# Layered transformer trunk with four mixing branches, gated merge and MLP

A Trainium2 kernel in raw Bass, and a series of changes to it. Each change is traced through the code, then its result is given.

Each layer runs as five engine programs inside one `nc.Block()`, ordered by named semaphores whose awaited counts mostly come from `nth`. Weight chunks land by DMA in halves in `raw`; the scalar engine copies them to `w_hi`, the vector engine subtracts to get `w_lo`, and the PE forms each product with them from three matmuls, with `chunk_used` freeing a ring of four chunks. Between chunks, `side_step` and `side_after` carry the attention, spatial-mixing and latent-attention branches. The buffer `gate_th` is shared: its part `th1` holds `d_in`, `w_uq` and `w_ukv` until the gates of branch 1 take the same bytes. Gpsimd computes the inverse RMS values, masks `w_s` and adds gated units into `merged`.

## The inputs

The reference program's inputs, by name, type and shape:

~~~text
x: float32 [1, 256, 1024]
g_pre_mix: float32 [2, 1024]
w_in: float32 [2, 1024, 6496]
a_ln_g: float32 [2, 256]
a_ln_b: float32 [2, 256]
a_w_s: float32 [2, 4, 128, 128]
a_b_s: float32 [2, 4, 128]
c_w_conv: float32 [2, 3, 256]
d_q_norm_g: float32 [2, 192]
d_w_uq: float32 [2, 192, 4, 96]
d_kv_norm_g: float32 [2, 128]
d_w_ukv: float32 [2, 128, 4, 128]
w_branch: float32 [2, 4, 256, 1024]
w_out: float32 [2, 1024, 1024]
g_post_mix: float32 [2, 1024]
g_pre_mlp: float32 [2, 1024]
w_mlp_in: float32 [2, 1024, 4096]
w_mlp_out: float32 [2, 4096, 1024]
g_post_mlp: float32 [2, 1024]
~~~

## The kernel

This version passes the check below. Parts that the changes do not touch are left out, as marked.

~~~python
from contextlib import ExitStack
import concourse.bass as bass
from concourse import mybir
F32 = mybir.dt.float32
F32R = mybir.dt.float32r
ALU = mybir.AluOpType
ACT = mybir.ActivationFunctionType
P = 128
NORM_EPS = 1e-6
LN_EPS = 1e-5
GELU_CUBE = 0.044715
GELU_SCALE = 0.7978845608028654
B_ROT = 16
D_NOPE, D_ROPE, D_V = 64, 32, 64
Q_LORA, KV_LORA = 192, 128
MASKED = -3.0e38
def hybrid_trunk(nc: bass.Bass, x_in: bass.AP, g_pre_mix: bass.AP, w_in: bass.AP, a_ln_g: bass.AP,
                 a_ln_b: bass.AP, a_w_s: bass.AP, a_b_s: bass.AP, c_w_conv: bass.AP,
                 d_q_norm_g: bass.AP, d_w_uq: bass.AP, d_kv_norm_g: bass.AP, d_w_ukv: bass.AP,
                 w_branch: bass.AP, w_out: bass.AP, g_post_mix: bass.AP, g_pre_mlp: bass.AP,
                 w_mlp_in: bass.AP, w_mlp_out: bass.AP, g_post_mlp: bass.AP,
                 rope_tables: bass.AP, out: bass.AP):
    L, D, _ = w_in.shape
    S = x_in.shape[1]
    T = S // P
    KT = D // P
    MIX = w_branch.shape[2]
    FT = MIX // P
    NB = w_branch.shape[1]
    HEADS, HD = MIX // 64, 64
    FF = w_mlp_in.shape[2]
    A_GROUPS = a_w_s.shape[1]
    D_IN = Q_LORA + KV_LORA + D_ROPE
    QK = D_NOPE + D_ROPE
    assert (T, KT, FT, NB, HEADS, A_GROUPS) == (2, 8, 2, 4, 4, 4)
    COL_AV, COL_C, COL_D = MIX, 5 * MIX, 8 * MIX
    COL_GATE = COL_D + D_IN
    CHUNK = 2048
    FFC = CHUNK // KT
    STEPS = FF // FFC
    C_D, C_FEAT, C_GATE, C_BRANCH, C_OUT, C_MLP = 4, 8, 12, 28, 32, 36
    CHUNKS = C_MLP + 2 * STEPS
    C_IN2, C_LOOP = C_MLP + 2, C_MLP + 4
    RAW, RING = 4, 4
    HALVES = 2 * CHUNKS
    assert CHUNKS % RING == 0 and STEPS % 2 == 0
    CONSTS = 9
    with ExitStack() as ctx:
        def sb(name, shape, dt=F32):
            return ctx.enter_context(nc.sbuf_tensor(name, shape, dt))[:]
        def sem(name):
            return ctx.enter_context(nc.semaphore(name))
        psum = ctx.enter_context(nc.psum_tensor("banks", [P, 8, 512], F32))[:]
        raw = sb("raw", [P, RAW, CHUNK // 2])
        w_hi = sb("w_hi", [P, RING, CHUNK], F32R)
        w_lo = sb("w_lo", [P, RING, CHUNK], F32R)
        x = sb("x", [P, T, D])
        xT_hi = sb("xT_hi", [P, KT, S], F32R)
        xT_lo = sb("xT_lo", [P, KT, S], F32R)
        brT_hi = sb("brT_hi", [P, NB * FT, S], F32R)
        brT_lo = sb("brT_lo", [P, NB * FT, S], F32R)
        gain_pre = sb("gain_pre", [P, D])
        gain_post = sb("gain_post", [P, D])
        proj = sb("proj", [P, T, 4 * MIX])
        hidden_rows = proj
        rows = sb("rows", [P, T * D])
        xn = rows.rearrange("p (t d) -> p t d", t=T)
        merged = rows.rearrange("p (j n) -> p j n", j=4)
        qD = rows[:, 0:T * HEADS * QK].rearrange("p (t h e) -> p t h e", t=T, h=HEADS)
        kD = rows[:, T * HEADS * QK:2 * T * HEADS * QK].rearrange("p (t h e) -> p t h e", t=T, h=HEADS)
        rope_tmp = rows[:, 2 * T * HEADS * QK:2 * T * HEADS * QK + 512].rearrange("p (a n) -> p a n", a=4)
        hidden_sq = rows[:, 0:512]
        hidden_relu = rows[:, 512:1536].rearrange("p (b n) -> p b n", b=2)
        gate_th = sb("gate_th", [P, NB * 2 * KT * P])
        gate_v = gate_th.rearrange("p (i j n) -> p i j n", i=NB, j=4)
        th1 = gate_th[:, 2048:4096]
        th2 = gate_th[:, 4096:6144]
        th3 = gate_th[:, 6144:8192]
        d_in = th1[:, 0:T * D_IN].rearrange("p (t n) -> p t n", t=T)
        w_uq = th1[:, 704:704 + 2 * HEADS * QK].rearrange("p (k n) -> p k n", k=2)
        w_ukv = th1[:, 1472:1472 + HEADS * (D_NOPE + D_V)]
        w_s = th2[:, 0:512].rearrange("p (g s) -> p g s", g=A_GROUPS)
        w_sT = th2[:, 512:1024].rearrange("p (g t) -> p g t", g=A_GROUPS)
        ln_g = th2[:, 1024:1280]
        ln_b = th2[:, 1280:1536]
        u2 = th2[:, 1536:2048]
        z = th3[:, 0:FT * (S + 2)].rearrange("p (f n) -> p f n", f=FT)
        conv = th3[:, 516:1028].rearrange("p (f n) -> p f n", f=FT)
        u_tmp = th3[:, 1028:1540]
        a_out = u_tmp
        av2 = sb("av2", [P, T, MIX])
        av_tmp = sb("av_tmp", [P, T, MIX])
        vD = sb("vD", [P, T, HEADS * D_V])
        qTB = sb("qTB", [P, FT, S])
        kTB = sb("kTB", [P, FT, S])
        qTD = sb("qTD", [P, HEADS, S])
        kTD = sb("kTD", [P, HEADS, S])
        cqT = qTD[:, 0:2, :]
        ckvT = qTD[:, 2, :]
        probs = sb("probs", [P, 2, 3 * P])
        probsT = sb("probsT", [P, 2, 3 * P])
        bias_s = sb("bias_s", [P, FT, P])
        vec_rows = sb("vec_rows", [9, P])
        vec_cols = sb("vec_cols", [P, 9])
        tables = sb("tables", [P, T, 2 * (B_ROT // 2 + D_ROPE // 2)])
        ident = sb("ident", [P, P])
        causal = sb("causal", [P, 2 * P])
        minus_half = sb("minus_half", [P, 4])
        norm_eps = sb("norm_eps", [P, 4])
        ln_eps = sb("ln_eps", [P, T])
        ss = sb("ss", [P, 2 * T, 2])
        ms = sb("ms", [P, 2 * T, 2])
        rstd = sb("rstd", [P, 4])
        ssD = sb("ssD", [P, 2, T])
        msD = sb("msD", [P, 2, T])
        rstdD = sb("rstdD", [P, 2, T])
        ln_stats = sb("ln_stats", [P, T, 6])
        ln_mv = sb("ln_mv", [P, T, 2])
        ln_ms = sb("ln_ms", [P, T])
        ln_rstd = sb("ln_rstd", [P, T])
        neg_max = sb("neg_max", [P, 2, T])
        row_sum = sb("row_sum", [P, 2, T, HEADS])
        inv_sum = sb("inv_sum", [P, 2, T, HEADS])
        start_mark = sb("start_mark", [P, 3])
        ones_row = sb("ones_row", [1, P])
        gain_row = gain_post[0:1, :]
        raw_landed = [sem(f"raw_landed{s}") for s in range(RAW)]
        hi_ready = sem("hi_ready")
        lo_ready = sem("lo_ready")
        chunk_used = sem("chunk_used")
        x_landed = [sem(f"x_landed{i}") for i in range(2 * T)]
        tables_landed = sem("tables_landed")
# ... lines 133 to 149 left out
        vec_psum = sem("vec_psum")
        ws_masked = sem("ws_masked")
        wsT_psum = sem("wsT_psum")
        vec_copied = sem("vec_copied")
# ... lines 154 to 208 left out
        unit_gated = sem("unit_gated")
        unit_added = sem("unit_added")
        merged_ready = sem("merged_ready")
        mergedT_psum = sem("mergedT_psum")
# ... lines 213 to 223 left out
        wait_passed = sem("wait_passed")
        latent_padded = sem("latent_padded")
        w_uq_padded = sem("w_uq_padded")
        SQUARES = [(0, "x", 0, 0)]
        for l in range(L):
            SQUARES += [(l, "x", 0, 1), (l, "y", 0, 0), (l, "x", 1, 0), (l, "y", 0, 1), (l, "x", 1, 1), (l, "y", 1, 0)]
            SQUARES += [(l + 1, "x", 0, 0), (l, "y", 1, 1)] if l + 1 < L else [(l, "y", 1, 1)]
        TAIL = 3
        PROJ_ORDER = ([(g, t) for g in range(2) for t in range(T)], [(g, t) for t in range(T) for g in range(2)])
        ORDER_C, ORDER_A, ORDER_B, ORDER_D = range(4)
        UNITS = [(i, t, h) for i in range(2) for t in range(T) for h in range(2)]
        UNITS += [(i, t, h) for t in range(T) for i in range(2, NB) for h in range(2)]
        FREES_CHUNK = [UNITS.index(u) for u in ((0, 1, 1), (1, 1, 1), (2, 1, 1), (3, 1, 1))]
        UNIT_PSUM = [n for n in range(len(UNITS)) if n not in FREES_CHUNK]
# ... lines 238 to 243 left out
        PAIRS = STEPS // 2 - 2
# ... lines 245 to 250 left out
        def shape_of(c):
            if c < C_D or C_GATE <= c < C_BRANCH:
                return 4, 512
            if c < C_FEAT:
                return 2, D_IN
            if c < C_BRANCH:
                return KT, 256
            if c < C_MLP:
                return 2, D
            return (KT, FFC) if c < C_IN2 or (c % 2 == 0 and c < CHUNKS - 3) else (2, D)
        def size_of(c):
            k, n = shape_of(c)
            return k * n
        def view(buf, c):
            k, n = shape_of(c)
            return buf[:, c % RING, 0:k * n].rearrange("p (k n) -> p k n", k=k)
        def both(c):
            return view(w_hi, c), view(w_lo, c)
        def nth(l, per_layer, i):
            return l * per_layer + i + 1
        def used(l, c):
            return nth(l, CHUNKS, c) + RING
        def split_done(l, c):
            return nth(l, HALVES, 2 * c + 1) + 2 * RING
        def row_half(k, t, h):
            return 4 * k + 2 * t + h
        def hidden_slot(k):
            return 4 if k == STEPS - 1 else 2 * (k % 2)
        def columns(h):
            return slice(h * (D // 2), (h + 1) * (D // 2))
        def apart(eng):
            eng.sem_inc(wait_passed, 1)
        block = ctx.enter_context(nc.Block())
        @block.sync
        def _(sp):
# ... lines 286 to 297 left out
            for l in range(L):
# ... lines 299 to 307 left out
                side = [
                    (vec_rows[0:6, :], c_w_conv[l].rearrange("k (f p) -> (k f) p", p=P)),
                    (vec_rows[6:7, :], d_q_norm_g[l, 0:P].unsqueeze(0)),
                    (vec_rows[7:8, 0:Q_LORA - P], d_q_norm_g[l, P:Q_LORA].unsqueeze(0)),
                    (vec_rows[8:9, :], d_kv_norm_g[l].unsqueeze(0)),
                    (w_s, a_w_s[l].rearrange("g t s -> t g s")),
                    (ln_g, a_ln_g[l].partition_broadcast(P)),
                    (ln_b, a_ln_b[l].partition_broadcast(P)),
                    (w_uq[:, 0, :], d_w_uq[l, 0:P].rearrange("r h e -> r (h e)")),
                    (w_uq[0:Q_LORA - P, 1, :], d_w_uq[l, P:Q_LORA].rearrange("r h e -> r (h e)")),
                    (w_ukv, d_w_ukv[l].rearrange("r h e -> r (h e)")),
                ]
# ... lines 320 to 361 left out
        def _(act):
            def split_half(l, c, h, i=0):
                q = 2 * c + h
                act.wait_ge(raw_landed[q % RAW], 16 * (l * (HALVES // RAW) + i * (8 // RAW) + q // RAW + 1))
                if h == 0:
                    act.wait_ge(chunk_used, nth(l, CHUNKS, c + 4 * i))
                n = size_of(c) // 2
                nc.scalar.copy(w_hi[:, c % RING, h * n:(h + 1) * n], raw[:, q % RAW, 0:n]).then_inc(hi_ready, 1)
            def split(l, c, i=0):
                for h in range(2):
                    split_half(l, c, h, i)
            def x_squares(l, k, t):
                for h in range(2):
                    if k == 0:
                        act.wait_ge(x_landed[2 * t + h], 16)
                    act.wait_ge(x_updated, nth(l, 8, row_half(0, t, h)) + (4 if k == 0 else 8))
                    nc.scalar.activation(xn[:, t, columns(h)], x[:, t, columns(h)], ACT.Square,
                                         scale=float(D) ** -0.5, accum_out=ss[:, t, h:h + 1]
                                         ).then_inc(ss_ready, 1)
            def y_square(l, k, t, h):
                if t == T - 1 and h == 1:
                    act.wait_ge(chunk_used, used(l, (C_MLP if k == 0 else CHUNKS) - 1))
                else:
                    act.wait_ge(y_psum, nth(l, 6, 3 * k + 2 * t + h))
                nc.scalar.activation(xn[:, t, columns(h)], psum[:, 2 * t + h, :], ACT.Square,
                                     scale=float(D) ** -0.5, accum_out=ss[:, T + t, h:h + 1]
                                     ).then_inc(ss_ready, 1)
            def xT_evacuate(l, k, t):
                for b in range(2):
                    act.wait_ge(xT_psum, nth(l, 8, row_half(k, t, b)))
                    nc.scalar.copy(xT_hi[:, 4 * b:4 * b + 4, t * P:(t + 1) * P],
                                   psum[:, 4 + 2 * t + b, :].rearrange("p (k n) -> p k n", k=4)
                                   ).then_inc(xT_hi_ready, 1)
            def gate_tanh(l, g, t):
                if t == 0:
                    act.wait_ge(gate_psum, nth(l, 8, g))
                else:
                    act.wait_ge(chunk_used, used(l, C_GATE + 2 * g + 1))
                nc.scalar.activation(gate_v[:, g // 2, 2 * t + g % 2, :], psum[:, 6 + t, :], ACT.Tanh,
                                     scale=0.5).then_inc(gate_ready, 1)
            def merged_hi(l, t):
                for b in range(2):
                    act.wait_ge(mergedT_psum, nth(l, 4, 2 * t + b))
                    nc.scalar.activation(xT_hi[:, 4 * b:4 * b + 4, t * P:(t + 1) * P],
                                         psum[:, 2 + 2 * t + b, :].rearrange("p (k n) -> p k n", k=4),
                                         ACT.Copy, scale=0.5).then_inc(mergedT_hi_ready, 1)
            def head_exp(l, h):
                for t in range(T):
                    act.wait_ge(scores_masked, nth(l, 16, 2 * h + t))
                    part = probs[:, h % 2, 0:P] if t == 0 else probs[:, h % 2, P:3 * P]
                    nc.scalar.activation(part, part, ACT.Exp, bias=neg_max[:, h % 2, t:t + 1], scale=-1.0,
                                         accum_out=row_sum[:, h // 4, t, h % 4:h % 4 + 1]).then_inc(probs_ready, 1)
            def head_copy(l, h):
                act.wait_ge(probsT_psum, nth(l, 8, h))
                nc.scalar.copy(probsT[:, h % 2, :], psum[:, 2, 0:3 * P]).then_inc(probsT_copied, 1)
            def branch_hi(l, i, src):
                nc.scalar.copy(brT_hi[:, FT * i:FT * i + FT, :].rearrange("p f n -> p (f n)"), src
                               ).then_inc(brT_hi_ready, 1)
            def side_step(l, s):
                if C_GATE < s <= C_BRANCH and (s - C_GATE) % 2 == 0:
                    gate_tanh(l, (s - C_GATE) // 2 - 1, 0)
                if s == 4:
# ... lines 424 to 427 left out
                    act.wait_ge(proj_copied, nth(l, 4, 3))
                    nc.scalar.activation(av_tmp, proj[:, :, 0:MIX], ACT.Square).then_inc(av_squared, 1)
                if s == 6:
                    act.wait_ge(av_inner, nth(l, 1, 0))
                    nc.scalar.activation(av_tmp, av_tmp, ACT.Tanh, scale=GELU_SCALE).then_inc(av_tanh, 1)
                    for n, dst in enumerate((qTB, kTB)):
                        act.wait_ge(qkTB_psum, nth(l, 2, n))
                        nc.scalar.copy(dst.rearrange("p f n -> p (f n)"), psum[:, 6 + n, :]).then_inc(qkTB_copied, 1)
                if s == 8:
# ... lines 437 to 440 left out
                    for t in range(T):
                        for n, (a, b) in enumerate(((0, Q_LORA), (Q_LORA, Q_LORA + KV_LORA))):
                            nc.scalar.activation(psum[:, 4 + t, a:b], psum[:, 4 + t, a:b], ACT.Square,
                                                 scale=float(b - a) ** -0.5, accum_out=ssD[:, n, t:t + 1]).then_inc(ssD_ready, 1)
                if s == 10:
                    act.wait_ge(d_latentT_psum, nth(l, 1, 0))
                    act.wait_ge(vec_copied, nth(l, 1, 0))
                    nc.scalar.activation(cqT[:, 0, :], psum[:, 4, 0:S], ACT.Copy, scale=vec_cols[:, 6:7])
                    nc.scalar.activation(ckvT, psum[:, 4, S:2 * S], ACT.Copy, scale=vec_cols[:, 8:9])
                    nc.scalar.activation(cqT[0:Q_LORA - P, 1, :], psum[0:Q_LORA - P, 5, 0:S], ACT.Copy,
                                         scale=vec_cols[0:Q_LORA - P, 7:8]).then_inc(d_latentT_copied, 1)
                if s == 11:
                    for t in range(T):
# ... lines 454 to 491 left out
            def proj_copy(l, g, t):
                if t == 0:
                    act.wait_ge(proj0_psum, nth(l, 2, g))
                else:
                    act.wait_ge(chunk_used, used(l, 2 * g + 1))
                nc.scalar.copy(proj[:, t, 512 * g:512 * g + 512], psum[:, 2 * t + g, :]).then_inc(proj_copied, 1)
# ... lines 498 to 554 left out
                def hidden_copy(t):
                    if t == 0:
                        act.wait_ge(hidden0_psum, nth(l, 1, 0))
                    else:
                        act.wait_ge(chunk_used, used(l, C_MLP + 1))
                    nc.scalar.copy(hidden_rows[:, t, 0:2 * FFC], psum[:, 2 * t, :]).then_inc(hidden_copied, 1)
# ... lines 561 to 602 left out
        def _(dve):
            v = nc.vector
            def split_half(l, c, h, i=0):
                q = 2 * c + h
                dve.wait_ge(hi_ready, nth(l, HALVES, q + 8 * i))
                n = size_of(c) // 2
                cut = slice(h * n, (h + 1) * n)
                v.tensor_tensor(w_lo[:, c % RING, cut], raw[:, q % RAW, 0:n],
                                w_hi[:, c % RING, cut].bitcast(F32), ALU.subtract).then_inc(lo_ready, 1)
            def split(l, c, i=0):
                for h in range(2):
                    split_half(l, c, h, i)
# ... lines 615 to 624 left out
            def xT_evacuate(l, k, t):
                for b in range(2):
                    dve.wait_ge(xT_hi_ready, nth(l, 8, row_half(k, t, b)))
                    cut = slice(t * P, (t + 1) * P)
                    v.tensor_tensor(xT_lo[:, 4 * b:4 * b + 4, cut],
                                    psum[:, 4 + 2 * t + b, :].rearrange("p (k n) -> p k n", k=4),
                                    xT_hi[:, 4 * b:4 * b + 4, cut].bitcast(F32), ALU.subtract
                                    ).then_inc(xT_lo_ready, 1)
            def scale_y(l, k, t, h):
                dve.wait_ge(gain_post_landed, 16 * nth(l, 2, k))
                dve.wait_ge(ss_ready, 2 * SQUARES.index((l, "y", k, t)) + h + 1)
                v.tensor_tensor(xn[:, t, columns(h)], psum[:, 2 * t + h, :], gain_post[:, columns(h)], ALU.mult
                                ).then_inc(y_scaled, 1)
            def residual(l, k, t):
                dve.wait_ge(rstd_ready, SQUARES.index((l, "y", k, t)) + 1)
                for h in range(2):
                    dve.wait_ge(y_scaled, nth(l, 8, row_half(k, t, h)))
                    v.scalar_tensor_tensor(x[:, t, columns(h)], xn[:, t, columns(h)], rstd[:, T + t:T + t + 1],
                                           x[:, t, columns(h)], ALU.mult, ALU.add).then_inc(x_updated, 1)
# ... lines 644 to 647 left out
                names = "abcd"[:len(shape) - 1]
                sizes = {names[i]: shape[i + 1] for i in range(len(names) - 1)}
                tmp = [rope_tmp[:, i, 0:size].rearrange(f"p ({' '.join(names)}) -> p {' '.join(names)}", **sizes)
                       for i in range(4)]
                v.tensor_tensor(tmp[0], x1, cos, ALU.mult)
                v.tensor_tensor(tmp[1], x2, sin, ALU.mult)
                v.tensor_tensor(tmp[2], x2, cos, ALU.mult)
                v.tensor_tensor(tmp[3], x1, sin, ALU.mult).then_inc(products, 1)
                dve.wait_ge(products, nth(l, per_layer, n))
                return tmp
            def table(offset, half, shape):
                t = tables[:, :, offset:offset + half]
                return t.unsqueeze(2).broadcast_to(shape) if len(shape) == 4 else t
            def head_mask(l, h):
                scale = -(float(HD) ** -0.5 if h < 4 else float(QK) ** -0.5)
                dve.wait_ge(scores_psum, nth(l, 8, h))
                bank = psum[:, h % 2, :]
                apart(dve)
                v.tensor_tensor_reduce(probs[:, h % 2, 0:P], bank[:, 0:P], causal[:, P:2 * P], scale, 3.0e38,
                                       ALU.add, ALU.min, neg_max[:, h % 2, 0:1]).then_inc(scores_masked, 1)
                v.tensor_tensor_reduce(probs[:, h % 2, P:3 * P], bank[:, P:3 * P], causal, scale, 3.0e38,
                                       ALU.add, ALU.min, neg_max[:, h % 2, 1:2]).then_inc(scores_masked, 1)
            def head_normalise(l, h):
                dve.wait_ge(probs_ready, nth(l, 16, 2 * h + 1))
                n = h % 4
                v.reciprocal(inv_sum[:, h // 4, :, n], row_sum[:, h // 4, :, n]).then_inc(inv_sum_ready, 1)
                dve.wait_ge(inv_sum_ready, nth(l, 8, h))
                for t in range(T):
                    part = probs[:, h % 2, 0:P] if t == 0 else probs[:, h % 2, P:3 * P]
                    v.tensor_scalar(part, part, inv_sum[:, h // 4, t, n:n + 1], None, ALU.mult
                                    ).then_inc(probs_normed, 1)
            def branch_lo(l, i, order, src):
                dve.wait_ge(brT_hi_ready, nth(l, 4, order))
                flat = "p f n -> p (f n)"
                v.tensor_tensor(brT_lo[:, FT * i:FT * i + FT, :].rearrange(flat), src,
                                brT_hi[:, FT * i:FT * i + FT, :].rearrange(flat).bitcast(F32), ALU.subtract
                                ).then_inc(brT_lo_ready, 1)
            def side_step(l, s):
                if s == 4:
                    v.memset(w_uq[Q_LORA - P:P, 1, :], 0.0).then_inc(w_uq_padded, 1)
                    if l == 0:
                        v.memset(cqT[Q_LORA - P:P, 1, :], 0.0).then_inc(latent_padded, 1)
                    dve.wait_ge(proj_copied, nth(l, 4, 3))
                    qk = proj[:, :, MIX:3 * MIX].rearrange("p t (h e) -> p t h e", e=HD)
                    h = B_ROT // 2
                    shape = [P, T, 2 * HEADS, h]
                    x1, x2 = qk[:, :, :, 0:h], qk[:, :, :, h:2 * h]
                    tmp = rope(l, x1, x2, table(0, h, shape), table(h, h, shape), shape,
                               ropeB_products, 0, 1)
                    v.tensor_tensor(x1, tmp[0], tmp[1], ALU.subtract)
                    v.tensor_tensor(x2, tmp[2], tmp[3], ALU.add).then_inc(ropeB_ready, 1)
                if s == 5:
                    dve.wait_ge(av_squared, nth(l, 1, 0))
                    v.tensor_scalar(av2, av_tmp, GELU_CUBE, 1.0, ALU.mult, ALU.add).then_inc(av_poly, 1)
                    dve.wait_ge(av_poly, nth(l, 1, 0))
                    v.tensor_tensor(av_tmp, av2, proj[:, :, 0:MIX], ALU.mult).then_inc(av_inner, 1)
                if s == 6:
                    dve.wait_ge(av_tanh, nth(l, 1, 0))
                    v.scalar_tensor_tensor(av2, av_tmp, 1.0, proj[:, :, 0:MIX], ALU.add, ALU.mult
                                           ).then_inc(av_gelu, 1)
                    dve.wait_ge(av_gelu, nth(l, 1, 0))
                    for t in range(T):
                        v.bn_stats(ln_stats[:, t, :], av2[:, t, :]).then_inc(ln_stats_ready, 1)
                    dve.wait_ge(ln_stats_ready, nth(l, 2, 1))
                    apart(dve)
                    for t in range(T):
                        v.bn_aggr(ln_mv[:, t, :], ln_stats[:, t, :]).then_inc(ln_mv_ready, 1)
                if s == 7:
                    dve.wait_ge(ln_rstd_ready, nth(l, 1, 0))
                    for t in range(T):
                        v.tensor_scalar(av2[:, t, :], av2[:, t, :], ln_mv[:, t, 0:1], ln_rstd[:, t:t + 1],
                                        ALU.subtract, ALU.mult).then_inc(ln_centred, 1)
                    dve.wait_ge(ln_centred, nth(l, 2, 1))
                    dve.wait_ge(side_landed, 16 * nth(l, 14, 13))
                    wide = [P, T, MIX]
                    v.tensor_tensor(av2, av2, ln_g.unsqueeze(1).broadcast_to(wide), ALU.mult).then_inc(ln_scaled, 1)
                    dve.wait_ge(ln_scaled, nth(l, 1, 0))
                    v.tensor_tensor(av2, av2, ln_b.unsqueeze(1).broadcast_to(wide), ALU.add).then_inc(ln_ready, 1)
                if s == 7:
                    split_half(l, s + 3, 0)
                    dve.wait_ge(rstdD_ready, nth(l, 1, 0))
                    for t in range(T):
                        for n, (a, b) in enumerate(((0, Q_LORA), (Q_LORA, Q_LORA + KV_LORA))):
                            last = v.tensor_scalar(d_in[:, t, a:b], d_in[:, t, a:b], rstdD[:, n, t:t + 1], None,
                                                   ALU.mult)
# ... lines 733 to 755 left out
                if s == 12:
# ... lines 757 to 764 left out
                    dve.wait_ge(ropeD_ready, nth(l, 2, 0))
                    kr = d_in[:, :, Q_LORA + KV_LORA:D_IN]
                    tmp = rope(l, kr[:, :, 0:h], kr[:, :, h:D_ROPE], table(o, h, [P, T, h]),
                               table(o + h, h, [P, T, h]), [P, T, h], ropeD_products, 1, 2)
# ... lines 769 to 808 left out
            def add_last(l, t, h):
                dve.wait_ge(unit_gated, nth(l, 16, UNITS.index((3, t, h))))
                dve.wait_ge(unit_added, nth(l, 8, 4 + 2 * t + h))
                j = 2 * t + h
                v.tensor_tensor(merged[:, j, :], merged[:, j, :], gate_v[:, 3, j, :], ALU.add
                                ).then_inc(merged_ready, 1)
            def merged_lo(l, t):
                for b in range(2):
                    dve.wait_ge(mergedT_hi_ready, nth(l, 4, 2 * t + b))
                    cut = slice(t * P, (t + 1) * P)
                    v.scalar_tensor_tensor(xT_lo[:, 4 * b:4 * b + 4, cut],
                                           psum[:, 2 + 2 * t + b, :].rearrange("p (k n) -> p k n", k=4), 0.5,
                                           xT_hi[:, 4 * b:4 * b + 4, cut].bitcast(F32),
                                           ALU.mult, ALU.subtract).then_inc(mergedT_lo_ready, 1)
# ... lines 823 to 825 left out
            for l in range(L):
# ... lines 827 to 899 left out
                def hidden(k, i=0):
# ... lines 901 to 907 left out
                    flat = "p f n -> p (f n)"
                    half = slice(hidden_slot(k), hidden_slot(k) + 2)
                    v.tensor_tensor(brT_lo[:, half, :].rearrange(flat), hidden_sq,
                                    brT_hi[:, half, :].rearrange(flat).bitcast(F32), ALU.subtract
# ... lines 912 to 937 left out
                scale_y(l, 1, 1, 1)
                if l + 1 < L:
                    split_half(l + 1, 2, 0)
                residual(l, 1, 1)
        @block.gpsimd
        def _(pool):
            g = nc.gpsimd
            sp_tables = rope_tables.rearrange("(t p) n -> p t n", p=P)
            g.memset(ident, 0.0).then_inc(consts_ready, 1)
            g.memset(causal, 0.0).then_inc(consts_ready, 1)
            g.memset(minus_half, -0.5).then_inc(consts_ready, 1)
            g.memset(vec_rows, 0.0).then_inc(consts_ready, 1)
            g.memset(ones_row, 1.0).then_inc(consts_ready, 1)
            g.memset(norm_eps, NORM_EPS).then_inc(consts_ready, 1)
            g.memset(ln_eps, 4 * LN_EPS).then_inc(consts_ready, 1)
            pool.wait_ge(consts_ready, 7)
            g.affine_select(out=ident, in_=ident, compare_op=ALU.not_equal, fill=1.0, base=0,
                            pattern=[[-1, P]], channel_multiplier=1).then_inc(consts_ready, 1)
            g.affine_select(out=causal[:, P:2 * P], in_=causal[:, P:2 * P], compare_op=ALU.is_ge, fill=MASKED,
                            base=0, pattern=[[-1, P]], channel_multiplier=1).then_inc(consts_ready, 1)
            def inverse_rms(n):
                _, which, _, t = SQUARES[n]
                row = t if which == "x" else T + t
                pool.wait_ge(ss_ready, 2 * n + 1)
                g.tensor_tensor(ms[:, row, 0:1], ss[:, row, 0:1], norm_eps[:, 0:1], ALU.add).then_inc(ms_ready, 1)
                pool.wait_ge(ms_ready, 2 * n + 1)
                pool.wait_ge(ss_ready, 2 * n + 2)
                g.tensor_tensor(ms[:, row, 1:2], ms[:, row, 0:1], ss[:, row, 1:2], ALU.add).then_inc(ms_ready, 1)
                pool.wait_ge(ms_ready, 2 * n + 2)
                g.tensor_tensor(rstd[:, row:row + 1], ms[:, row, 1:2], minus_half[:, 0:1], ALU.pow
                                ).then_inc(rstd_ready, 1)
            pool.dma_start(tables, sp_tables).then_inc(tables_landed, 16)
            for l in range(L):
                for n in range(0 if l == 0 else 8 * l + 1, 8 * l + 2):
                    inverse_rms(n)
                pool.wait_ge(side_landed, 16 * nth(l, 14, 13))
                apart(pool)
                g.affine_select(out=w_s, in_=w_s, compare_op=ALU.is_ge, fill=0.0, base=0,
                                pattern=[[0, A_GROUPS], [-1, P]], channel_multiplier=1).then_inc(ws_masked, 1)
                pool.wait_ge(ln_mv_ready, nth(l, 2, 1))
                g.tensor_tensor(ln_ms, ln_mv[:, :, 1], ln_eps, ALU.add).then_inc(ln_ms_ready, 1)
                pool.wait_ge(ln_ms_ready, nth(l, 1, 0))
                g.tensor_tensor(ln_rstd, ln_ms, minus_half[:, 0:T], ALU.pow).then_inc(ln_rstd_ready, 1)
                pool.wait_ge(ssD_ready, nth(l, 4, 3))
                g.tensor_tensor(msD.rearrange("p n t -> p (n t)"), ssD.rearrange("p n t -> p (n t)"), norm_eps,
                                ALU.add).then_inc(msD_ready, 1)
                pool.wait_ge(msD_ready, nth(l, 1, 0))
                g.tensor_tensor(rstdD.rearrange("p n t -> p (n t)"), msD.rearrange("p n t -> p (n t)"),
                                minus_half, ALU.pow).then_inc(rstdD_ready, 1)
                for i in range(1, NB - 1):
                    for j in range(4):
                        pool.wait_ge(unit_gated, nth(l, 16, UNITS.index((i, j // 2, j % 2))))
                        if i > 1:
                            pool.wait_ge(unit_added, nth(l, 8, 4 * (i - 2) + j))
                        g.tensor_tensor(merged[:, j, :], merged[:, j, :], gate_v[:, i, j, :], ALU.add
                                        ).then_inc(unit_added, 1)
                for n in range(8 * l + 2, min(8 * l + 9, 8 * L)):
                    inverse_rms(n)
        @block.tensor
        def _(pe):
            def product(dst, lhs, rhs, first, last):
                (l_hi, l_lo), (r_hi, r_lo) = lhs, rhs
                nc.tensor.matmul(dst, l_hi, r_hi, start=first, stop=False)
                nc.tensor.matmul(dst, l_hi, r_lo, start=False, stop=False)
                return nc.tensor.matmul(dst, l_lo, r_hi, start=False, stop=last)
            def wait_chunk(l, c, i=0):
                pe.wait_ge(lo_ready, split_done(l, c + 4 * i))
            def transpose_x(l, k, t):
                for b in range(2):
                    pe.wait_ge(xn_ready, nth(l, 8, row_half(k, t, b)))
                    for j in range(4):
                        kt = 4 * b + j
                        last = nc.tensor.transpose(psum[:, 4 + 2 * t + b, j * P:(j + 1) * P],
                                                   xn[:, t, kt * P:(kt + 1) * P], ident)
                    last.then_inc(xT_psum, 1)
            def transpose_merged(l, t):
                for b in range(2):
                    pe.wait_ge(merged_ready, nth(l, 4, 2 * t + b))
                    for j in range(4):
                        last = nc.tensor.transpose(psum[:, 2 + 2 * t + b, j * P:(j + 1) * P],
                                                   merged[:, 2 * t + b, j * P:(j + 1) * P], ident)
                    last.then_inc(mergedT_psum, 1)
            def xT(kt, cut=slice(0, S)):
                return xT_hi[:, kt, cut], xT_lo[:, kt, cut]
            def tokens(t):
                return slice(t * P, (t + 1) * P)
            def feature_major(l, c, bank, f=None):
                hi, lo = both(c)
                for f in range(2) if f is None else (f,):
                    cut = slice(f * P, (f + 1) * P)
                    for kt in range(KT):
                        last = product(psum[:, bank, f * S:(f + 1) * S], (hi[:, kt, cut], lo[:, kt, cut]), xT(kt),
                                       kt == 0, kt == KT - 1)
                return last
            def keep_warm(n):
                for _ in range(n):
                    nc.tensor.transpose(psum[:, 3, 0:P], ident, ident)
            def hidden_transposes(l, t):
                pe.wait_ge(hidden_copied, nth(l, 2, t))
                for k in range(2):
                    for f in range(2):
                        last = nc.tensor.transpose(psum[:, 1 + 2 * k, f * S + t * P:f * S + (t + 1) * P],
                                                   hidden_rows[:, t, k * FFC + f * P:k * FFC + (f + 1) * P], ident)
                    if t == 1:
                        last.then_inc(hiddenT_psum, 1)
            def pair_scores(l, p):
# ... lines 1044 to 1051 left out
                for h in (2 * p, 2 * p + 1):
                    n = h % 4
                    part = slice(64 * (n % 2), 64 * (n % 2) + 64)
                    heads.append((qTB[part, n // 2, :], kTB[part, n // 2, :]) if h < 4 else
                                 (qTD[0:QK, n, :], kTD[0:QK, n, :]))
# ... lines 1057 to 1078 left out
                    for h in range(2):
                        n = 2 * f + h
                        v = (proj[:, t, 3 * MIX + HD * n:3 * MIX + HD * n + HD] if p < 2 else
                             vD[:, t, D_V * n:D_V * n + D_V])
                        last = nc.tensor.matmul(bank[64 * h:64 * h + 64, t * P:S], v, probsT[:, h, 2 * t * P:(2 + t) * P],
                                                start=t == 0, stop=t == 1)
                last.then_inc(attn_psum, 1)
            def side_after(l, c):
                if c == 3:
                    pe.wait_ge(side_landed, 16 * nth(l, 14, 13))
                    apart(pe)
                    nc.tensor.transpose(psum[:, 6, 0:9], vec_rows, ident[0:9, 0:9]).then_inc(vec_psum, 1)
                    pe.wait_ge(ws_masked, nth(l, 1, 0))
                    for g in range(A_GROUPS):
                        last = nc.tensor.transpose(psum[:, 7, g * P:(g + 1) * P], w_s[:, g, :], ident)
                    last.then_inc(wsT_psum, 1)
                if c == 5:
                    pe.wait_ge(ropeB_ready, nth(l, 1, 0))
                    pe.wait_ge(wsT_copied, nth(l, 1, 0))
                    for n in range(2):
                        for f in range(FT):
                            for t in range(T):
                                o = MIX * (1 + n) + f * P
                                last = nc.tensor.transpose(psum[:, 6 + n, f * S + t * P:f * S + (t + 1) * P],
                                                           proj[:, t, o:o + P], ident)
                        last.then_inc(qkTB_psum, 1)
                if c == 9:
                    pe.wait_ge(d_normed, nth(l, 1, 0))
                    pe.wait_ge(ssD_ready, nth(l, 4, 3))
                    for t in range(T):
                        nc.tensor.transpose(psum[:, 4, t * P:(t + 1) * P], d_in[:, t, 0:P], ident)
                        nc.tensor.transpose(psum[:, 4, S + t * P:S + (t + 1) * P],
                                            d_in[:, t, Q_LORA:Q_LORA + KV_LORA], ident)
                        last = nc.tensor.transpose(psum[0:Q_LORA - P, 5, t * P:(t + 1) * P],
                                                   d_in[:, t, P:Q_LORA], ident)
                    last.then_inc(d_latentT_psum, 1)
                if c == 10:
                    pe.wait_ge(d_latentT_copied, nth(l, 1, 0))
                    pe.wait_ge(qkTB_copied, nth(l, 2, 1))
                    pe.wait_ge(w_uq_padded, nth(l, 1, 0))
                    pe.wait_ge(latent_padded, 1)
                    for t in range(T):
                        dst = psum[:, 4 + t, 0:HEADS * QK]
                        nc.tensor.matmul(dst, cqT[:, 0, tokens(t)], w_uq[:, 0, :], start=True, stop=False)
                        nc.tensor.matmul(dst, cqT[:, 1, tokens(t)], w_uq[:, 1, :], start=False, stop=True
                                         ).then_inc(qD_psum, 1)
                    for t in range(T):
                        nc.tensor.matmul(psum[:, 6 + t, :], ckvT[:, tokens(t)], w_ukv, start=True, stop=True
                                         ).then_inc(kvD_psum, 1)
                if c in (12, 13):
                    n = c - 12
                    pe.wait_ge(ropeD_ready, nth(l, 2, n))
                    pe.wait_ge(qkvD_copied, nth(l, 1, 0))
                    if n == 1:
                        pe.wait_ge(qkTD_copied, nth(l, 4, 1))
                    src = (qD, kD)[n]
                    for b in range(2):
                        for j in range(2):
                            for t in range(T):
                                last = nc.tensor.transpose(psum[0:QK, 4 + b, j * S + t * P:j * S + (t + 1) * P],
                                                           src[:, t, 2 * b + j, :], ident)
                        last.then_inc(qkTD_psum, 1)
                if c == 14:
                    pe.wait_ge(ln_ready, nth(l, 1, 0))
                    pe.wait_ge(qkTD_copied, nth(l, 4, 3))
                    for g in range(A_GROUPS):
                        part = slice(64 * (g % 2), 64 * (g % 2) + 64)
                        for t in range(T):
                            o = (g // 2) * S + t * P
                            last = nc.tensor.matmul(psum[part, 4, o:o + P], av2[:, t, 64 * g:64 * g + 64],
                                                    w_sT[:, g, :], start=True, stop=True)
                    last.then_inc(sv_psum, 1)
                if c in (16, 18, 20, 22):
                    pair_values(l, (c - 16) // 2)
                if 14 <= c < 22:
                    head_transpose(l, c - 14)
                if c in (13, 15, 17, 19):
                    pair_scores(l, (c - 13) // 2)
            pe.wait_ge(consts_ready, CONSTS)
            for l in range(L):
# ... lines 1159 to 1233 left out
                def output(l, c, t, h):
                    hi, lo = both(c)
                    for j in range(2):
                        kt = 2 * (c - C_OUT) + j
                        last = product(psum[:, 2 * t + h, :], xT(kt, tokens(t)),
                                       (hi[:, j, columns(h)], lo[:, j, columns(h)]), kt == 0, kt == KT - 1)
                    return last
# ... lines 1241 to 1276 left out
                def mlp_in(k, c, i=0, f=None):
                    wait_chunk(l, c, i)
                    return feature_major(l, c, 4 + k % 2, f)
# ... lines 1280 to 1315 left out
_INS = ['x', 'g_pre_mix', 'w_in', 'a_ln_g', 'a_ln_b', 'a_w_s', 'a_b_s', 'c_w_conv', 'd_q_norm_g', 'd_w_uq',
        'd_kv_norm_g', 'd_w_ukv', 'w_branch', 'w_out', 'g_post_mix', 'g_pre_mlp', 'w_mlp_in', 'w_mlp_out',
        'g_post_mlp']
ROPE_THETA = 500000.0
# ... lines 1320 to 1328 left out
def kernel(**inputs):
# ... lines 1330 to 1336 left out
    for name, a in [(n, inputs[n]) for n in _INS] + [('rope_tables', _rope_tables(shape[1]))]:
        a = _np.ascontiguousarray(a)
        arrays[f"in_{name}_dram"] = a
        args.append(nc.dram_tensor(f"in_{name}_dram", a.shape, _mybir.dt.from_np(a.dtype), kind="ExternalInput").ap())
    args.append(nc.dram_tensor("out_0_dram", shape, F32, kind="ExternalOutput").ap())
# ... lines 1342 to 1345 left out
~~~

## The check

Each version is built for the chip and then run in the instruction-level simulator with its race detector on. The run must end, and the outputs must be finite and agree with the reference within bounds. A version can fail by a data race (a PSUM bank conflict among them), a semaphore race, a deadlock, NaN or inf, wrong values, a read of memory that it has not written, or a refusal by the build. The simulator fills memory that was never written with NaN and refuses most reads of bytes that still belong to an earlier tile.

## Change 1, to the kernel above

~~~diff
--- before.py
+++ after.py
@@ -684,9 +684,6 @@
                                 ).then_inc(brT_lo_ready, 1)
             def side_step(l, s):
                 if s == 4:
-                    v.memset(w_uq[Q_LORA - P:P, 1, :], 0.0).then_inc(w_uq_padded, 1)
-                    if l == 0:
-                        v.memset(cqT[Q_LORA - P:P, 1, :], 0.0).then_inc(latent_padded, 1)
                     dve.wait_ge(proj_copied, nth(l, 4, 3))
                     qk = proj[:, :, MIX:3 * MIX].rearrange("p t (h e) -> p t h e", e=HD)
                     h = B_ROT // 2
@@ -974,6 +971,13 @@
                 apart(pool)
                 g.affine_select(out=w_s, in_=w_s, compare_op=ALU.is_ge, fill=0.0, base=0,
                                 pattern=[[0, A_GROUPS], [-1, P]], channel_multiplier=1).then_inc(ws_masked, 1)
+                if l > 0:
+                    pool.wait_ge(unit_added, nth(l - 1, 8, 7))
+                pool.wait_ge(ws_masked, nth(l, 1, 0))
+                g.memset(w_uq[Q_LORA - P:P, 1, :], 0.0).then_inc(w_uq_padded, 1)
+                if l == 0:
+                    pool.wait_ge(w_uq_padded, 1)
+                    g.memset(cqT[Q_LORA - P:P, 1, :], 0.0).then_inc(latent_padded, 1)
                 pool.wait_ge(ln_mv_ready, nth(l, 2, 1))
                 g.tensor_tensor(ln_ms, ln_mv[:, :, 1], ln_eps, ALU.add).then_inc(ln_ms_ready, 1)
                 pool.wait_ge(ln_ms_ready, nth(l, 1, 0))
~~~

The two zero-fills of the padding rows of `w_uq` and `cqT` move from the vector engine's `side_step` to the gpsimd stream after the masking of `w_s`, with waits added around them. Two things are to be checked: whether the wait on `unit_added` orders every earlier access of the `th1` bytes before the `w_uq` fill, and whether `w_uq_padded` and `latent_padded` reach the PE's awaited counts only after their fills.

`th1` is columns 2048:4096 of `gate_th`, the bytes of `gate_v[:, 1, :, :]`. Gpsimd's own adds with `i = 1` read them, each after `unit_gated`. `nth(l - 1, 8, 7)` is 8l, all eight adds of every earlier layer, so the fill follows those reads. `w_uq_padded` gains one per layer from its fill and the PE awaits l + 1; `latent_padded` gains one and the PE awaits 1. Both places hold.

The third place is what follows the last fill. In layer 0, `g.memset(cqT[Q_LORA - P:P, 1, :], 0.0)` covers partitions 64 to 127, and `g.tensor_tensor(ln_ms, ...)` over all 128 comes next. The simulator deals an instruction's partitions to the Q7 cores from its first one: core 0 writes 64-79 in the fill, core 4 writes them in the add.

The Trainium skill's "GPSIMD Engine Reference" says a core starts the next instruction once its own share is done, unless a completion semaphore is awaited. The add awaits `ln_mv_ready`, from `bn_aggr`; only the PE awaits `latent_padded`. Two cores can write the same 16 partitions at once, a data race.

Verdict: it fails with a data race.

Result: the version failed with a data race.

~~~text
RaceCondition: Serialization hazard (Pool instruction with Q7 core 0 writing SBUF partitions 64-79 then Pool instruction with Q7 core 4 writing SBUF partitions 64-79): the earlier instruction is Pool instruction #24 and engine Pool is only synchronized with Pool instructions through #23 when the current instruction issues; two Q7 cores both reading, or both writing, the same 16 SBUF partitions at the same time can corrupt data and hang the Pool engine (seen on trn2 hardware). Make the Pool engine wait for the earlier instruction's completion before it issues the current one.
Earlier instruction:
I-2759 :  PL Memset wait:S[w_uq_padded]>=1 out=[dt.float32@qTD_set+65792:[[1024, 64], [1, 256]]] mode=Const constant=0  update:S[latent_padded]++1
Current instruction:
[cut]
~~~

## Change 2, to the kernel above

~~~diff
--- before.py
+++ after.py
@@ -1115,8 +1115,7 @@
                 if c == 10:
                     pe.wait_ge(d_latentT_copied, nth(l, 1, 0))
                     pe.wait_ge(qkTB_copied, nth(l, 2, 1))
-                    pe.wait_ge(w_uq_padded, nth(l, 1, 0))
-                    pe.wait_ge(latent_padded, 1)
+                    rest = slice(0, Q_LORA - P)
                     for t in range(T):
                         dst = psum[:, 4 + t, 0:HEADS * QK]
                         nc.tensor.matmul(dst, cqT[:, 0, tokens(t)], w_uq[:, 0, :], start=True, stop=False)
~~~

The PE's waits on `w_uq_padded` and `latent_padded` before the `w_uq` matmuls are removed, and a slice `rest` is defined in their place. Two things are to be checked: whether the rows that the second matmul contracts over in `cqT` and `w_uq` are all rows it needs and are written, and whether the remaining waits order any zero-fill of those rows before that matmul.

`cqT[:, 1, tokens(t)]` and `w_uq[:, 1, :]` span 128 partitions, so the second matmul contracts over 128 rows; `rest` is used nowhere. Only rows 0:64 are needed, since `Q_LORA - P` is 64. Rows 64:128 of `w_uq` are still zeroed in step 4 of every layer, and those of `cqT` in layer 0, so no unwritten byte is read and the extra rows meet zero weights.

In step 4 both fills precede `rope` on the vector queue. They write from partition 64, quadrant 2, while the first `rope` product writes `rope_tmp` from partition 0. By the Trainium skill's "VectorE: DVE Perf Modes", an output in another start quadrant holds an instruction until every earlier vector instruction has finished. `ropeB_ready` is incremented after that product.

The PE's transposes wait for `ropeB_ready` at l + 1 and then increment `qkTB_psum`; the scalar engine's two copies wait for that and increment `qkTB_copied`. The kept `pe.wait_ge(qkTB_copied, nth(l, 2, 1))` awaits 2l + 2, both copies of layer l, so it puts the fills before the matmul.

Verdict: it passes the check.

Result: the version passed the check.

## Change 3, to the kernel above

~~~diff
--- before.py
+++ after.py
@@ -974,6 +974,11 @@
                 apart(pool)
                 g.affine_select(out=w_s, in_=w_s, compare_op=ALU.is_ge, fill=0.0, base=0,
                                 pattern=[[0, A_GROUPS], [-1, P]], channel_multiplier=1).then_inc(ws_masked, 1)
+                if l > 0:
+                    pool.wait_ge(unit_added, nth(l - 1, 8, 7))
+                g.memset(w_uq[Q_LORA - P:P, 1, :], 0.0).then_inc(w_uq_padded, 1)
+                if l == 0:
+                    g.memset(cqT[Q_LORA - P:P, 1, :], 0.0).then_inc(latent_padded, 1)
                 pool.wait_ge(ln_mv_ready, nth(l, 2, 1))
                 g.tensor_tensor(ln_ms, ln_mv[:, :, 1], ln_eps, ALU.add).then_inc(ln_ms_ready, 1)
                 pool.wait_ge(ln_ms_ready, nth(l, 1, 0))
~~~

Gpsimd zero-fills of the padding rows of `w_uq` and `cqT` are added after the `w_s` masking, beside the vector engine's fills of the same rows, incrementing the same semaphores. Two things are to be checked: whether the two engines' writes to the same bytes are ordered against each other, and whether the PE's waits on `w_uq_padded` and `latent_padded` pass only after all fills for that layer.

The vector engine's `w_uq` fill in step 4 waits for nothing that follows the gpsimd fill: of the later gpsimd increments, `w_uq_padded` and `latent_padded` go to the PE and `ln_rstd_ready` reaches the vector engine only in step 7. In the other direction, gpsimd awaits neither padding semaphore. The two writes are unordered. `w_uq_padded` now gains two per layer while the PE awaits l + 1, and `latent_padded` gains two against an awaited 1, so neither wait covers all fills.

A conflict stands earlier, inside the gpsimd stream. In layer 0 the `if l > 0` wait is off, so `g.memset(w_uq[Q_LORA - P:P, 1, :], 0.0)` directly follows the `g.affine_select` on `w_s`, with no wait on `ws_masked`. The mask covers 128 partitions and puts Q7 core 4 on 64-79; the fill starts at 64 and puts core 0 there. The Trainium skill's "GPSIMD Engine Reference" says program order does not hold one core for another.

Core 0 can write those partitions while core 4 still does. This needs only the gpsimd fill to issue, whereas the cross-engine overlap needs both fills, so it is met no later.

Verdict: it fails with a data race.

Result: the version failed with a data race.

~~~text
RaceCondition: Serialization hazard (Pool instruction with Q7 core 4 writing SBUF partitions 64-79 then Pool instruction with Q7 core 0 writing SBUF partitions 64-79): the earlier instruction is Pool instruction #22 and engine Pool is only synchronized with Pool instructions through #21 when the current instruction issues; two Q7 cores both reading, or both writing, the same 16 SBUF partitions at the same time can corrupt data and hang the Pool engine (seen on trn2 hardware). Make the Pool engine wait for the earlier instruction's completion before it issues the current one.
Earlier instruction:
[cut]
~~~
